# A change to a kernel

A Trainium2 kernel in raw Bass. Each change is traced through the code before it is run; then its result is given, and at the end why.

## The inputs

From the reference program:

~~~python
D_MODEL = 1024
BATCH = 1
SEQ = 512
DEPTH = 2
MEM_LEN = 256
SB_HEADS = 8
SB_HEAD_DIM = 64
SB_WIDTH = SB_HEADS * SB_HEAD_DIM
SB_BLOCK = 128
GDN_HEADS = 4
GDN_HEAD_DIM = 128
GDN_WIDTH = GDN_HEADS * GDN_HEAD_DIM
GDN_CHUNK = 64
CONV_WIDTH = 4
MIX_WIDTH = SB_WIDTH + GDN_WIDTH
OFF_SB = 3 * SB_WIDTH
OFF_GQKV = OFF_SB + 3 * GDN_WIDTH
OFF_GZ = OFF_GQKV + GDN_WIDTH
OFF_GA = OFF_GZ + GDN_HEADS
N_IN = OFF_GA + GDN_HEADS
XATTN_HEADS = 4
XATTN_HEAD_DIM = D_MODEL // XATTN_HEADS
D_FF = 2816
RMS_EPS = 1e-6
L2_EPS = 1e-6
F32 = jnp.float32
HEAD_DIM = 64
D_MIX = D_MODEL
N_HEADS_FOX = D_MIX // (2 * HEAD_DIM)
N_HEADS_DIL = D_MIX // (2 * HEAD_DIM)
D_FOX = N_HEADS_FOX * HEAD_DIM
D_DIL = N_HEADS_DIL * HEAD_DIM
N_IN_2 = 4 * D_FOX + N_HEADS_FOX + 4 * D_DIL
PLE_DIM = 256
ROPE_THETA = 500000.0
ROPE_DIM = HEAD_DIM // 4
DILATED_PATTERNS = ((128, 1), (512, 4), (2048, 16))
BLOCK = 128
EPS = 1e-6
NEG = -1e30
FORGET_BIAS_INIT = 3.0
_drawn_inputs = setup_inputs
def setup_inputs(seed=0):
    out = dict(first_inputs(seed))
    for name, value in second_inputs(seed + 1).items():
        if name != "x":
            out[name + "_2"] = value
    return out
def setup_inputs(seed=0):
    import zlib
    import numpy as np
    out = dict(_drawn_inputs(seed))
    spreads = {}
    factors = {'ffn1_norm': 4.939,
     'sb_out_norm': 4.295,
     'gdn_out_norm': 6.884,
     'xattn_norm': 8.0,
     'mem_norm': 8.0,
     'ffn2_norm': 7.545,
     'final_norm': 3.119,
     'norm_g_2': 3.229,
     'b_f_2': 47.808,
     'qk_norm_g_2': 5.925,
     'ple_norm_g_2': 12.395}
    for name, (base, spread) in spreads.items():
        noise = np.random.default_rng([zlib.crc32(name.encode()), seed]).standard_normal(out[name].shape)
        drawn = base * np.exp(spread * noise) if base else spread * noise
        out[name] = jnp.asarray(drawn.astype(out[name].dtype))
    for name, factor in factors.items():
        out[name] = (out[name] * factor).astype(out[name].dtype)
    return out
~~~

## The kernel

This version passes the check below. Parts that the changes do not touch are left out, as marked.

~~~python
import numpy as np
import concourse.bass as bass
from concourse import mybir
F32 = mybir.dt.float32
F32R = mybir.dt.float32r
I32 = mybir.dt.int32
ALU = mybir.AluOpType
ACT = mybir.ActivationFunctionType
AX = mybir.AxisListType
P = 128
D = 1024
S = 512
M = 256
DEPTH = 2
# ... lines 15 to 40 left out
    at, off = {}, 0
    for name, n in parts:
        at[name] = (off, n)
# ... lines 44 to 57 left out
        at, n = CON[name]
# ... lines 59 to 68 left out
        at = CON["levels"][0] + n * HALF
        c[:, at:at + HALF] = (i // (2 * b) == j // (2 * b)) & (i // b % 2 == 1) & (j // b % 2 == 0)
    at = CON["levels"][0] + (LEVELS - 1) * HALF
# ... lines 72 to 90 left out
        at = CON["dilated"][0] + (TB - 1 - n) * P
# ... lines 92 to 95 left out
class Signal:
    def __init__(self, k, name, count):
        self.sem, self.base = k.semaphore(name), k.claim(name, count)
# ... lines 99 to 121 left out
class Kernel:
    RAWS, HIGHS, BANKS = 3, 2, 4
    PARTS = (4, 2)
    def __init__(self, nc, slabs):
        self.nc, self.slabs = nc, slabs
        self.top = -(-nc.sbuf_base // 64) * 64
        self.counts, self.semaphores = {}, {}
        self.order = []
# ... lines 130 to 133 left out
        raw = self.top
        self.raw = keep("slab_raw", [P, self.RAWS, SLAB])
        self.wl = self.at("slab_lo", [P, self.RAWS, SLAB], raw, F32R)
# ... lines 137 to 154 left out
        self.loaded = [nc.alloc_semaphore(f"slab_loaded_{j}") for j in range(self.RAWS)]
        self.hi_ready = nc.alloc_semaphore("slab_hi_ready")
        self.split_done = nc.alloc_semaphore("slab_split")
# ... lines 158 to 167 left out
        self.act_done = nc.alloc_semaphore("act_applied")
        self.hid_ready = nc.alloc_semaphore("hidden")
        self.hh_ready = nc.alloc_semaphore("hidden_hi")
        self.hl_ready = nc.alloc_semaphore("hidden_lo")
        self.gated = nc.alloc_semaphore("gated")
        self.params_in = nc.alloc_semaphore("params_in")
# ... lines 174 to 179 stand in the diff
        self.first_split = self.gated, self.claim("gated", parts)
    def semaphore(self, name):
        if name not in self.semaphores:
            self.semaphores[name] = self.nc.alloc_semaphore(name)
        return self.semaphores[name]
# ... lines 185 to 187 left out
    def clear(self):
        counting = [*self.loaded, self.hi_ready, self.split_done, self.slab_used, self.half_done,
# ... lines 190 to 196 left out
    def at(self, name, shape, offset, dt=F32):
# ... lines 198 to 204 left out
    def claim(self, what, n=1):
        at = self.counts.get(what, 0)
        self.counts[what] = at + n
        return at
    def c(self, name, lo=0, n=None):
        at, size = CON[name]
        return self.con[:, at + lo:at + lo + (size - lo if n is None else n)]
# ... lines 212 to 215 left out
    def first_load(self, sp, q):
        part, a, b = self.first_parts(0)[q]
        t = slice(a * 2 * P, b * 2 * P)
        sp.dma_start(self.raw[:, 0, t], self.slabs[self.order[0][0]][:, t]).then_inc(self.x_in[a], 16)
    def first_high(self, act, g, q):
# ... lines 221 to 223 left out
        self.nc.scalar.activation(self.wh[:, g, t], self.raw[:, g, t], ACT.Copy) \
            .then_inc(self.hi_ready if part is None else self.first_hi[0], 1)
    def first_low(self, dve, g, q):
        part, a, b = self.first_parts(g)[q]
        t = slice(a * 2 * P, b * 2 * P)
        dve.wait_ge(*((self.hi_ready, g + 1) if part is None else (self.first_hi[0], self.first_hi[1] + part + 1)))
        self.nc.vector.tensor_tensor(self.wl[:, g, t], self.raw[:, g, t], self.wh[:, g, t].bitcast(F32), ALU.subtract) \
            .then_inc(self.split_done if part is None else self.first_split[0], 1)
    def first_ready(self, pe, g, i):
        for part, a, b in self.first_parts(g):
            if i == a:
                pe.wait_ge(*((self.split_done, g + 1) if part is None else (self.first_split[0], self.first_split[1] + part + 1)))
    def load(self, sp, g):
        if g < len(self.order):
            at, w, *half = self.order[g]
            if g >= self.RAWS:
                sp.wait_ge(self.slab_used, g - self.RAWS + 1)
            to, of = self.raw[:, g % self.RAWS, 0:w], self.slabs[at][:, 0:w]
# ... lines 242 to 244 left out
            sp.dma_start(to, of).then_inc(self.loaded[g % self.RAWS], 16)
    def high(self, act, g):
        if g < len(self.order):
            w = self.order[g][1]
            act.wait_ge(self.loaded[g % self.RAWS], 16 * (g // self.RAWS + (g % self.RAWS > 0)))
            if g >= self.HIGHS:
                act.wait_ge(self.slab_used, g - self.HIGHS + 1)
            self.nc.scalar.activation(self.wh[:, g % self.HIGHS, 0:w], self.raw[:, g % self.RAWS, 0:w],
                                      ACT.Copy).then_inc(self.hi_ready, 1)
    def low(self, dve, g):
        if g < len(self.order):
            w = self.order[g][1]
            dve.wait_ge(self.hi_ready, g + 1)
# ... lines 258 to 263 stand in the diff
        dve.wait_ge(self.hi_ready, g + 1)
        ins = self.nc.vector.tensor_tensor(self.wl[:, g % self.RAWS, t], self.raw[:, g % self.RAWS, t],
                                           self.wh[:, g % self.HIGHS, t].bitcast(F32), ALU.subtract)
        if half:
            ins.then_inc(self.split_done, 1)
    def weights(self, g):
        return lambda at, n=P: (self.wh[:, g % self.HIGHS, at:at + n], self.wl[:, g % self.RAWS, at:at + n])
    def wide_weights(self, g, i):
        return tuple(a.rearrange("p (s k c) -> p k s c", s=2, k=KC // 2)[:, i]
                     for a in (self.wh[:, g % self.HIGHS, :], self.wl[:, g % self.RAWS, :]))
    def products(self, out, left, right, start, stop):
        for n, (a, c) in enumerate(((0, 0), (0, 1), (1, 0))):
# ... lines 276 to 310 left out
class NextX:
    ADDS = KC - 1
    def __init__(self, k, x, gain):
        self.k, self.x, self.gain = k, x, gain
        self.x0 = k.claim("x", KC) if x is not None else None
        self.sq0, self.add0 = k.claim("sq", KC), k.claim("adds", self.ADDS)
# ... lines 317 to 319 left out
    def high(self, act, c):
        k = self.k
        k.nc.scalar.activation(self.x[0][:, c, :], k.h[:, c, :], ACT.Copy, scale=self.gain[:, c:c + 1]) \
# ... lines 323 to 329 left out
    def scalar(self, act, c):
        if self.x is not None:
# ... lines 332 to 339 left out
    def add(self, dve, c):
        k, nc = self.k, self.k.nc
        if c >= 1:
# ... lines 343 to 345 left out
            nc.vector.tensor_tensor(k.sumsq[:], k.sumsq[:], k.sq[:, c % 2, :], ALU.add).then_inc(k.sums, 1)
    def vector(self, dve, c):
        if self.x is not None:
            self.low(dve, c)
        self.add(dve, c)
class Norm:
    def __init__(self, k, x, columns=False):
        self.k, self.x, self.columns = k, x, columns
        self.total0 = k.claim("total")
        self.log0 = k.claim("norm_steps", 2 if columns else 1)
        self.ready = k.claim("norms") + 1
# ... lines 357 to 400 left out
class FoldedX(NextX):
# ... lines 402 to 413 left out
    def vector(self, dve, c):
        super().vector(dve, c)
        if c >= 1:
# ... lines 417 to 419 left out
            self.k.nc.vector.tensor_tensor(self.sum2[:], self.sum2[:], self.sq2[:, c % 2, :], ALU.add) \
                .then_inc(self.added.sem, 1)
class FoldedNorm(Side):
    FIRST = 8
    def __init__(self, k, x):
        self.k, self.x = k, x
        self.total0 = k.claim("total")
        self.ready = k.claim("norms") + 1
        self.first, self.logs = k.sq[:, 0, :], k.sq[:, 1, :]
# ... lines 429 to 431 left out
    def norm_tensor(self, pe):
# ... lines 433 to 435 left out
        for n, total in enumerate((k.sumsq, self.x.sum2)):
# ... lines 437 to 441 left out
    def norm_scalar(self, act):
# ... lines 443 to 450 left out
        nc.scalar.activation(self.first, self.logs, ACT.Exp, scale=-0.5).then_inc(self.scaled.sem, 1)
        for n, a in enumerate((k.rstd, k.rcol)):
# ... lines 453 to 457 left out
    def norm_vector(self, dve):
# ... lines 459 to 462 left out
        for n, (a, logs) in enumerate(((k.rstd, self.logs), (k.rcol, self.col_logs[:]))):
            dve.wait_ge(*self.scaled.at(n + 6))
            nc.vector.tensor_tensor(a[:], a[:], logs, ALU.add).then_inc(self.made.sem, 1)
        dve.wait_ge(k.rstd_ready, self.ready)
    def vector(self, dve, s):
# ... lines 468 to 470 left out
        if 0 <= c < KC:
            k.nc.vector.scalar_tensor_tensor(out=k.h[:, c, :], in0=k.h[:, c, :], scalar=k.fin[:, c:c + 1],
                                             in1=self.first, op0=ALU.mult, op1=ALU.mult)
class Run:
    def __init__(self, slabs, at, width, moving, evac, kind="pair", extra=None, before=None):
        self.slabs, self.at, self.width, self.moving, self.evac = slabs, at, width, moving, evac
        self.kind, self.extra, self.before = kind, extra, before
# ... lines 478 to 480 left out
class Project(Stage):
    def __init__(self, k, runs, x=None, norm=None, sides=(), first=False):
        self.k, self.x, self.norm, self.sides, self.first = k, x, norm, list(sides), first
# ... lines 484 to 486 left out
        self.slabs = [(r, i) for r in runs for i in range(r.slabs)]
        self.g0 = k.claim("slab", len(self.slabs))
        self.jobs = []
        for s, (r, i) in enumerate(self.slabs):
            k.order.append((r.at + i - i % 2, r.width, i % 2) if r.kind == "wide" else (r.at + i, r.width))
# ... lines 492 to 494 left out
            elif r.kind == "wide":
                made = [*((k.half_done, k.claim("half") + 1) for n in range(r.moving[2] // P - 1)), ends] if i % 2 else []
            elif r.kind == "tokens" and r.moving[2] == M:
                made = [ends]
            else:
                made = [(k.half_done, k.claim("half") + 1), ends]
            self.jobs.append([Job(k.claim("job"), *m) for m in made])
        for r in runs:
            r.evac.claim(k)
# ... lines 504 to 516 left out
    def scalar(self, act):
        for s, (r, i) in enumerate(self.slabs):
            for side in self.sides:
                side.scalar(act, s)
            if s == 0 and self.norm is not None:
# ... lines 522 to 524 left out
            if (s or not self.first) and not (self.split_later and s == len(self.slabs) - 1):
# ... lines 526 to 528 left out
    def vector(self, dve):
        k = self.k
        for s, (r, i) in enumerate(self.slabs):
            for side in self.sides:
                side.vector(dve, s)
            for n, job in enumerate(self.jobs[s]):
                if s == 0 and n == 0 and self.norm is not None:
# ... lines 536 to 540 left out
            if (s or not self.first) and not (self.split_later and s == len(self.slabs) - 1):
# ... lines 542 to 544 left out
    def tensor(self, pe):
        k = self.k
        for s, (r, i) in enumerate(self.slabs):
            for side in self.sides:
                side.tensor(pe, s)
            early = self.first and s < len(k.PARTS)
            if not early:
                pe.wait_ge(k.split_done, self.g0 + s + 1)
            if r.before is not None:
# ... lines 554 to 557 left out
            fresh = self.x is not None and s == 0
# ... lines 559 to 568 left out
            if s == 0 and self.norm is not None and not self.first:
                self.norm.norm_tensor(pe)
    def pair(self, pe, r, s, fresh, early):
# ... lines 572 to 576 left out
        if fresh:
            for i in range(KC):
# ... lines 579 to 581 left out
                first, last = product(0, i), product(1, i)
        else:
            for i in range(KC):
                if early:
                    k.first_ready(pe, s, i)
                first = product(0, i)
# ... lines 588 to 591 left out
        first.then_inc(k.half_done, 1)
# ... lines 593 to 606 left out
    def wide(self, pe, r, s, i):
# ... lines 608 to 610 left out
        for tb, job in enumerate(jobs):
# ... lines 612 to 634 left out
    def gate(self, pe, r, s, fresh, i):
# ... lines 636 to 639 left out
        def plain(out, t):
# ... lines 641 to 649 left out
        if r.evac.last(i):
            gate(k.ps[:, jobs[0].bank, :]).then_inc(jobs[0].sem, 1)
            for half, (out, t) in enumerate(r.evac.halves(k, jobs)):
                mm = plain(out, t)
# ... lines 654 to 656 left out
        else:
            plain(k.ps[:, jobs[0].bank, :], slice(0, S)).then_inc(jobs[0].sem, 1)
            gate(k.ps[:, jobs[1].bank, :]).then_inc(jobs[1].sem, 1)
class Evacuation:
    def claim(self, k):
        pass
# ... lines 663 to 666 left out
class CopyOut(Evacuation):
    def __init__(self, dest, rows, cols=S, scale=None, then=None):
        self.dest, self.rows, self.cols, self.scale, self.then = dest, rows, cols, scale, then
    def scalar(self, k, act, jobs, n, i):
        if self.then is not None:
# ... lines 672 to 674 left out
    def vector(self, k, dve, jobs, n, i):
        to, of = self.dest[:, 2 * i + n, 0:self.cols], k.ps[:, jobs[n].bank, 0:self.cols]
        if self.scale is None:
# ... lines 678 to 687 left out
        to = self.dest[:, 2 * n:2 * n + 2, i * 2 * P:(i + 1) * 2 * P]
# ... lines 689 to 695 left out
        to = self.dest[:, n, i // 2 * S:(i // 2 + 1) * S]
        k.nc.vector.tensor_scalar(to, k.ps[:, jobs[n].bank, :], self.columns[:, n:n + 1], None, ALU.mult) \
            .then_inc(k.bank_free, 1)
class AddOut(Evacuation):
    def __init__(self, scale, next_x):
        self.scale, self.next_x = scale, next_x
    def chunk(self, jobs, n, i):
        return 2 * i + n if len(jobs) == 2 else i // 2
    def vector(self, k, dve, jobs, n, i):
        h = k.h[:, self.chunk(jobs, n, i), :]
        k.nc.vector.scalar_tensor_tensor(out=h, in0=k.ps[:, jobs[n].bank, :], scalar=self.scale, in1=h,
                                         op0=ALU.mult, op1=ALU.add).then_inc(k.bank_free, 1)
# ... lines 708 to 712 left out
class SwigluOut(Evacuation):
    def __init__(self, hh, hl, silu, hid):
        self.hh, self.hl, self.silu, self.hid = hh, hl, silu, hid
    def claim(self, k):
        self.n0 = k.claim("hidden", FC)
        self.a0 = k.claim("act", FC)
    def vector(self, k, dve, jobs, n, i):
        to = (self.silu, self.hid)[n][:, i % 2, :]
        k.nc.vector.tensor_tensor(to, k.ps[:, jobs[n].bank, :], k.rstd[:], ALU.mult).then_inc(k.bank_free, 1)
    def scalar(self, k, act, jobs, n, i):
# ... lines 723 to 726 left out
        else:
            act.wait_ge(k.hid_ready, self.n0 + i + 1)
            k.nc.scalar.activation(self.hh[:, i, :], self.hid[:, i % 2, :], ACT.Copy).then_inc(k.hh_ready, 1)
# ... lines 730 to 739 left out
class GateOut(Evacuation):
# ... lines 741 to 743 left out
    def claim(self, k):
        self.a0, self.g0 = k.claim("act", KC), k.claim("gated", KC)
        if self.next_x is None:
            self.half_ready = k.claim("half") + 1
            self.mixed0 = k.claim("gated", 2)
    def last(self, i):
        return self.next_x is None and i == KC - 1
# ... lines 751 to 761 left out
    def mix_half(self, k, dve, jobs, i, half):
# ... lines 763 to 766 left out
        k.nc.vector.tensor_tensor(h, h, a, ALU.add).then_inc(k.bank_free, 1)
    def scalar(self, k, act, jobs, n, i):
# ... lines 769 to 773 left out
        if self.next_x is not None:
            act.wait_ge(k.bank_free, jobs[1].n + 1)
            self.next_x.scalar(act, i)
    def finish(self, k, dve, jobs, n, i):
# ... lines 778 to 787 left out
        k.nc.vector.tensor_tensor(h, h, a, ALU.add).then_inc(k.bank_free, 1)
        if self.next_x is not None:
# ... lines 790 to 873 left out
    at, n = PAR1[name]
    return k.par1[:, l, at:at + n]
def par2(k, l, name):
    at, n = PAR2[name]
    return k.par2[:, l, at:at + n]
class HeadNorm(Side):
# ... lines 880 to 912 left out
    def scalar(self, act, s):
        nc, ps = self.k.nc, self.k.ps
        for p, t, a, job in self.turned(s, 3):
# ... lines 916 to 918 left out
            nc.scalar.activation(self.turn_hi[:], a, ACT.Copy).then_inc(self.turn_hi_ready.sem, 1)
        for p, a, job, is_q in self.due(s, 1):
# ... lines 921 to 927 left out
            nc.scalar.activation(self.sq_hi[:], self.buf(p), ACT.Copy).then_inc(self.hi_ready.sem, 1)
# ... lines 929 to 962 left out
    def by_cosine(self, dve, s):
        nc = self.k.nc
        for p, t, a, job in self.turned(s, 4):
# ... lines 966 to 968 left out
            nc.vector.tensor_tensor(a, a, self.sine(p, t), ALU.add).then_inc(self.done.sem, 1)
    def vector(self, dve, s):
# ... lines 971 to 981 left out
        for p, a, job, is_q in self.due(s, 2):
# ... lines 983 to 986 left out
            if job[3] is None:
                dve.wait_ge(*self.normed.at(p + 1))
                dve.sem_inc(self.done.sem, 1)
# ... lines 990 to 1088 left out
class SplitInput(Side):
    def __init__(self, k, src, hi, lo, buf, after):
        self.k, self.src, self.hi, self.lo, self.buf, self.after = k, src, hi, lo, buf, after
# ... lines 1092 to 1096 left out
    def scalar(self, act, s):
        if s == 1:
            act.wait_ge(*self.landed.at(16))
            self.k.nc.scalar.activation(self.hi[:], self.buf[:], ACT.Copy).then_inc(self.hi_ready.sem, 1)
# ... lines 1101 to 1108 left out
UNITS = TB * GD_HEADS
# ... lines 1110 to 1133 left out
class Mixer(Stage):
# ... lines 1135 to 1137 left out
        self.k, self.l, self.x, self.qk, self.v, self.raw, self.z, self.tokens = k, l, x, qk, v, raw, z, tokens
        self.memT, self.mem_gain = memT, gain
        at = hbm(STREAM1, l * SLABS1, "gdn")
# ... lines 1141 to 1155 left out
        self.ident, self.after = (k.at(f"sb_{n}", [P, P], k.sumsq_at + at, F32R) for n, at in (("identity", 0), ("after", 512)))
# ... lines 1157 to 1223 left out
        at = KEY_AT[c][TB - 1 - tb]
# ... lines 1225 to 1290 left out
    def tensor(self, pe):
# ... lines 1292 to 1295 left out
        def scores(p):
            order = ((0, 2), (1, 0), (0, 0), (1, 1), (0, 1), (1, 3), (0, 3), (1, 2))
# ... lines 1298 to 1345 left out
        def slab_ready(s):
            if s >= 1:
                pe.wait_ge(*self.banks_free.at(s))
            pe.wait_ge(k.split_done, self.g0 + s + 1)
# ... lines 1350 to 1364 left out
        pe.wait_ge(k.split_done, self.g0)
# ... lines 1366 to 1534 left out
    def tensor_scan(self, pe):
# ... lines 1536 to 1546 left out
        for c in range(TB):
            if c >= 1:
# ... lines 1549 to 1555 left out
                if c == 1:
                    pe.wait_ge(*self.mem_split.at(1))
                    pe.wait_ge(k.split_done, self.g0 + SB_HEADS + 1)
# ... lines 1559 to 1578 left out
    def scalar(self, act):
        k, nc, g = self.k, self.k.nc, self.gates
        raw, sc = self.raw, self.scores()
# ... lines 1582 to 1612 left out
        nc.scalar.activation(self.ident[:], k.c("ident"), ACT.Copy).then_inc(self.signs.sem, 1)
        nc.scalar.activation(self.after[:], k.c("cumul", 0, P), ACT.Copy, scale=-1e30).then_inc(self.signs.sem, 1)
# ... lines 1615 to 1619 left out
        for p in range(self.PAIRS):
# ... lines 1621 to 1630 left out
            nc.scalar.activation(self.prob[:, 0:3 * S], sc[:, 0:3 * S], ACT.Copy).then_inc(self.turned_copied.sem, 1)
# ... lines 1632 to 1641 left out
            if p >= 1:
                for c in range(4 * p - 4, 4 * p):
                    act.wait_ge(*self.conv_ready.at(c + 1))
                    nc.scalar.activation(raw[:, c, :], self.acc[c % 4], ACT.Silu).then_inc(self.conv_silu.sem, 1)
# ... lines 1646 to 1681 left out
        for c in range(TB):
            act.wait_ge(*self.w_ready.at(c + 1))
            nc.scalar.activation(self.of(self.kbg, c), self.bank(c), ACT.Copy).then_inc(self.w_copied.sem, 1)
# ... lines 1685 to 1703 left out
        to, col = (self.kend, g.kend) if part else (self.kbg, g.bg)
# ... lines 1705 to 1717 left out
    def vector(self, dve):
        k, nc, g = self.k, self.k.nc, self.gates
        raw, ps, sc = self.raw, self.k.ps, self.scores()
# ... lines 1721 to 1945 left out
    def vector_scan(self, dve):
# ... lines 1947 to 1951 left out
        for c in range(TB):
# ... lines 1953 to 1967 left out
            else:
# ... lines 1969 to 1974 left out
                nc.vector.tensor_tensor(then, then, self.bank(2 + c % 2), ALU.add).then_inc(self.state_ready.sem, 1)
# ... lines 1976 to 1981 left out
class GdnNorm(Side):
# ... lines 1983 to 1992 left out
    def scalar(self, act, s):
# ... lines 1994 to 2016 left out
        elif s == 5:
            for c in range(4):
                act.wait_ge(*self.gated.at(c + 1))
                nc.scalar.activation(self.x[0][:, 4 + c, :], self.y[:, c, :], ACT.Copy).then_inc(self.hi_ready.sem, 1)
        elif s == 4:
            act.wait_ge(*self.mixer.normed.at(12))
            for c in range(4):
                nc.scalar.activation(self.x[0][:, c, :], self.mixer.o[:, c, :], ACT.Copy).then_inc(self.mixer.hi_ready.sem, 1)
# ... lines 2025 to 2107 left out
class CrossAttend(Stage):
    TURNED = 6
    def __init__(self, k, slabs, x, queries, to, at, q, kt, v):
        self.k, self.x, self.queries, self.to, self.q, self.kt, self.v = k, x, queries, to, q, kt, v
# ... lines 2112 to 2114 left out
        self.jobs = [[Job(k.claim("job"), k.half_done, k.claim("half") + 1),
                      Job(k.claim("job"), k.slab_used, self.g0 + s + 1)] for s in range(2)]
# ... lines 2117 to 2122 left out
        self.mx, self.nm, self.sm, self.ri = (
            k.scratch(n, [P, B], at + 12288 + 32 * i)
            for i, n in enumerate(("row_max", "minus_row_max", "row_sum", "row_scale")))
# ... lines 2126 to 2144 left out
    def tensor(self, pe):
# ... lines 2146 to 2159 left out
        def slab(s):
            pe.wait_ge(k.split_done, self.g0 + s + 1)
            w = k.weights(self.g0 + s)
            for c, job in enumerate(self.jobs[s]):
# ... lines 2164 to 2213 left out
    def scalar(self, act):
# ... lines 2215 to 2221 left out
        def scale(u):
            act.wait_ge(*self.inv_ready.at(u + 1))
            nc.scalar.activation(self.weights(u), self.weights(u), ACT.Copy, scale=self.col(self.ri, u)) \
# ... lines 2225 to 2231 left out
        def copy_first(h):
# ... lines 2233 to 2235 left out
            nc.scalar.activation(self.pt[:, h % 2, 0, :], ps[:, self.TURNED, :], ACT.Copy) \
              .then_inc(self.pt_first.sem, 1)
        def high(h):
            for c in (2 * h, 2 * h + 1):
                act.wait_ge(*self.y_ready.at(c + 1))
                nc.scalar.activation(self.to[0][:, c, :], k.sq[:, c % 2, :], ACT.Copy).then_inc(self.hi_ready.sem, 1)
# ... lines 2242 to 2255 left out
    def vector(self, dve):
# ... lines 2257 to 2277 left out
        def queries(s):
            for n, job in enumerate(self.jobs[s]):
# ... lines 2280 to 2318 left out
class AttendPairs(Stage):
    TURNED = 4
    OUT = 6
    UNITS = 3
    BLOCKS = ((0, 1), (2,), (3,))
    WIDTH = (384, 384, 512)
    def __init__(self, k, before, heads, slab, gates, to, at, scores, bias, value, table, gate):
        self.k, self.to, self.scores, self.bias, self.value, self.table, self.gate = k, to, scores, bias, value, table, gate
        self.before, self.heads, self.gates, self.n, self.x = before, heads, gates, len(before.slabs), to
        before.split_later = True
# ... lines 2329 to 2331 left out
        k.order.append((slab, SLAB))
        self.g0 = k.claim("slab")
        self.jobs = [Job(k.claim("job"), k.half_done, k.claim("half") + 1),
                     Job(k.claim("job"), k.slab_used, self.g0 + 1)]
        for c, job in enumerate(self.jobs):
# ... lines 2337 to 2339 left out
        self.nm, self.sm, self.ri = (
            k.scratch(n, [P, 8], at + 24576 + 32 * i) for i, n in enumerate(("minus_row_max", "row_sum", "row_scale")))
# ... lines 2342 to 2371 left out
        at = 2 * sum(self.WIDTH[:n]) + c * self.WIDTH[n]
        return self.prob[:, at:at + self.WIDTH[n]]
    def blocks(self, u):
        at = 0
# ... lines 2376 to 2383 left out
    def tensor(self, pe):
        k, nc = self.k, self.k.nc
        units, pairs = HEADS2 * self.UNITS, HEADS2
        def score(u):
# ... lines 2388 to 2390 left out
            for i, (tb, at) in enumerate(self.blocks(u)):
# ... lines 2392 to 2437 left out
        pe.wait_ge(k.split_done, self.g0 + 1)
# ... lines 2439 to 2470 left out
    def scalar(self, act):
# ... lines 2472 to 2482 left out
        def keep(u):
# ... lines 2484 to 2486 left out
            if self.by_scalar(u):
                nc.scalar.activation(self.kept(u, 0), self.half(u, 0), ACT.Copy).then_inc(self.pt_a.sem, 1)
            nc.scalar.activation(self.kept(u, 1), self.half(u, 1), ACT.Copy).then_inc(self.pt_b.sem, 1)
        def high(p):
            act.wait_ge(*self.y_ready.at(p + 1))
            nc.scalar.activation(xh[:, p, :], y[:, p % 2, :], ACT.Copy).then_inc(self.hi_ready.sem, 1)
# ... lines 2493 to 2511 left out
    def vector(self, dve):
# ... lines 2513 to 2515 left out
        def top(u):
# ... lines 2517 to 2520 left out
            for c in range(2):
                for tb, at in self.blocks(u):
                    ins = nc.vector.tensor_tensor_reduce(self.weights(u, c)[:, at], self.bank(u, c)[:, at],
                                                         self.table(u // self.UNITS)[:, S - (tb + 1) * P:S],
                                                         -1.0, 3e38, ALU.add, ALU.min,
# ... lines 2526 to 2555 left out
        for side in self.before.sides:
            if side is not self.heads:
# ... lines 2558 to 2579 left out
class RopeTables(Side):
# ... lines 2581 to 2595 left out
    def vector(self, dve, s):
# ... lines 2597 to 2601 left out
        elif s == 1:
# ... lines 2603 to 2607 left out
            chain(nc.vector.tensor_scalar(turns[:], turns[:], self.MAGIC, None, ALU.add))
            chain(nc.vector.tensor_scalar(turns[:], turns[:], -self.MAGIC, None, ALU.add))
            for c in self.STEPS:
                chain(nc.vector.scalar_tensor_tensor(out=ang[:], in0=turns[:], scalar=-c, in1=ang[:],
                                                     op0=ALU.mult, op1=ALU.add))
# ... lines 2613 to 2616 left out
        elif s == 3:
# ... lines 2618 to 2620 left out
            nc.vector.tensor_scalar(cos, cos, -2.0, 1.0, ALU.mult, ALU.add).then_inc(self.done.sem, 1)
# ... lines 2622 to 2626 left out
class BiasTables:
# ... lines 2628 to 2633 left out
    def make(self, k, dve, chain):
# ... lines 2635 to 2637 left out
        for at in (0, 64):
            half = slice(at, at + 64)
            chain(nc.vector.tensor_tensor(self.pick[half], k.c("ident", at, HEADS2)[half],
                                          k.c("ident", at + 32, HEADS2)[half], ALU.add))
# ... lines 2642 to 2644 left out
class Ffn(Stage):
    HALF, BLOCK, COLS = FC // 2, KC // 2, S // 2
    NORM_AT = 5
    UNITS, LAST = 7, FC + KC
    A11, S1, S2, A12, S3, S4, A22 = range(UNITS)
    def __init__(self, k, name_at, x, gain, next_x, sides=(), first=False):
        self.k, self.x, self.gain, self.next_x, self.first = k, x, gain, next_x, first
# ... lines 2652 to 2659 stand in the diff
            for j in range(half * self.HALF, (half + 1) * self.HALF):
                self.add("plain" if j < self.plain else "seven", j, at_in + j, SLAB)
            for c in range(KC):
                self.add("deep", (c, half), at_out + 2 * c + half, FSLAB)
        self.sevens = [s for s, a in enumerate(self.slabs) if a.kind == "seven"]
        n = len(self.sevens)
        self.n0, self.a0, self.p0 = k.claim("hidden", FC), k.claim("act", FC), k.claim("plain_hidden", self.plain)
# ... lines 2667 to 2678 left out
        self.free = {dt: a[:, self.plain:].rearrange("p j n s -> p (j n) s") for dt, a in self.hid.items()}
# ... lines 2680 to 2682 left out
        self.fifths = k.at("fifth_product", [P, 2, self.COLS], k.xa_at + 6 * 2048)
    def add(self, kind, j, at, width):
        k, g = self.k, self.g0 + len(self.slabs)
        k.order.append((at, width))
        if kind == "plain":
            made = [(k.half_done, k.claim("half") + 1), (k.slab_used, g + 1)]
# ... lines 2689 to 2694 stand in the diff
        return self.sevens.index(s)
    def hidden(self, j, dt=F32R):
        n = j % self.HALF
        return tuple(self.spare[dt][:, 7 + 8 * i, :] if n == self.HALF - 1 else self.hid[dt][:, n, i, :] for i in range(2))
    def group(self, s):
        j = self.slabs[s].j
        return 2 if j == self.plain else (j // self.HALF + j + 1) % 2
    def raw_half(self, a, s, half):
        return a[:, self.slabs[s].g % self.k.RAWS, half * 2 * S:(half + 1) * 2 * S]
# ... lines 2704 to 2719 left out
    def parts(self, s, u, n):
        if u in (self.S2, self.S3, self.S4):
            i = (self.S2, self.S3, self.S4).index(u)
            t = slice(n * P, (n + 1) * P)
            return self.highs(s, 4 + i, 1)[:, t], self.sums(s, F32R)[:, i, t]
        c, half = {self.A11: (0, 0), self.S1: (1, 0), self.A12: (0, 1), self.A22: (1, 1)}[u]
        t = slice((2 * n + c) * P, (2 * n + c + 1) * P)
        return self.highs(s, 2 * half, 2)[:, t], self.raw_half(self.k.wl, s, half)[:, t]
# ... lines 2728 to 2734 left out
    def more(self, s):
        return s or not self.first
    def sync(self, sp):
        for s in range(len(self.slabs)):
            if s == self.LAST + 1:
                for side in self.sides:
# ... lines 2741 to 2746 stand in the diff
        k = self.k
        for s, slab in enumerate(self.slabs):
            for side in self.sides:
                side.tensor(pe, s)
            for job in slab.jobs:
                if job.n >= k.BANKS:
                    pe.wait_ge(k.bank_free, job.n - k.BANKS + 1)
            if slab.kind == "plain":
# ... lines 2755 to 2757 left out
            else:
                self.tensor_deep(pe, s)
    def tensor_plain(self, pe, s):
        k, slab = self.k, self.slabs[s]
        w, (xh, xl) = k.weights(slab.g), k.xa
# ... lines 2763 to 2768 stand in the diff
            for i in range(KC):
                if early:
                    k.first_ready(pe, s, i)
                elif i == self.NORM_AT:
                    self.norm.norm_tensor(pe)
                self.x.input_ready(pe, i)
                first, last = product(0, i), product(1, i)
        else:
            for i in range(KC):
                if early:
                    k.first_ready(pe, s, i)
                first = product(0, i)
# ... lines 2781 to 2784 left out
        first.then_inc(k.half_done, 1)
# ... lines 2786 to 2793 left out
    def tensor_seven(self, pe, s):
        k, n = self.k, self.nth(s)
        gate, up, third = self.banks(s)
        for u, out in enumerate((gate, third, up, gate, up, third, up)):
            if n == 0 and u == self.A11:
                pe.wait_ge(*self.x_lo.at(self.UNITS))
            if u == self.A11:
                pe.wait_ge(*self.unit_lo.at(2 * n + 1))
            elif u == self.S2:
                pe.wait_ge(*self.unit_lo.at(2 * n + 2))
            elif u == self.A12:
                pe.wait_ge(k.split_done, self.slabs[s].g + 1)
            if u == self.S2:
                pe.wait_ge(*self.seeded.at(n + 1))
            elif u == self.S3:
                pe.wait_ge(*self.joined.at(2 * n + 1))
            elif u == self.A22:
                pe.wait_ge(*self.joined.at(2 * n + 2))
            mm = self.tensor_unit(s, u, out, u < self.S2)
            mm.then_inc(self.part.sem if u < self.A22 else k.slab_used, 1)
    def tensor_deep(self, pe, s):
        k, slab = self.k, self.slabs[s]
        c, half = slab.j
        w = k.weights(slab.g)
        pe.wait_ge(k.split_done, slab.g + 1)
# ... lines 2819 to 2824 left out
    def scalar(self, act):
        k = self.k
        for s, slab in enumerate(self.slabs):
# ... lines 2828 to 2832 left out
            if now is not None and slab.kind == "plain":
                self.scalar_enter(act, s)
                continue
            if slab.kind == "plain":
                act.wait_ge(k.bank_free, slab.jobs[0].n + 1)
                a = self.hidden(slab.j, F32)[0]
                k.nc.scalar.activation(a, a, ACT.Silu).then_inc(k.act_done, 1)
# ... lines 2840 to 2845 stand in the diff
            self.scalar_x(act, s, 0)
            if slab.kind != "deep":
                if slab.kind == "plain":
                    act.wait_ge(k.hid_ready, self.p0 + slab.j + 1)
                else:
                    act.wait_ge(k.bank_free, slab.jobs[1].n + 1)
                k.nc.scalar.activation(self.hidden(slab.j)[0], self.hidden(slab.j, F32)[1], ACT.Copy).then_inc(k.hh_ready, 1)
# ... lines 2853 to 2856 left out
            if now is not None:
                self.scalar_seed(act, now)
            if ahead is not None:
                self.scalar_first(act, ahead)
            if now is not None:
                self.scalar_keep(act, now)
            if ahead is not None:
                self.scalar_sums(act, ahead)
            if now is not None:
                self.scalar_silu(act, now, 0)
                self.scalar_silu(act, now, 1)
    def scalar_enter(self, act, s):
        k, slab, now, ahead = self.k, self.slabs[s], s + 1, s + 2
# ... lines 2870 to 2879 left out
        k.nc.scalar.activation(self.hidden(slab.j)[0], product, ACT.Copy).then_inc(k.hh_ready, 1)
        self.scalar_silu(act, now, 0)
        self.scalar_silu(act, now, 1)
    def scalar_ready(self, act, s):
        k, g = self.k, self.slabs[s].g
        act.wait_ge(k.loaded[g % k.RAWS], 16 * (g // k.RAWS + (g % k.RAWS > 0)))
        act.wait_ge(k.slab_used, g - 1)
    def scalar_second(self, act, s):
        k = self.k
        k.nc.scalar.activation(self.highs(s, 2, 2), self.raw_half(k.raw, s, 1), ACT.Copy).then_inc(k.hi_ready, 1)
    def scalar_first(self, act, s):
        k = self.k
        act.wait_ge(*self.summed.at(4 * self.nth(s) + 2))
        k.nc.scalar.activation(self.highs(s, 0, 2), self.raw_half(k.raw, s, 0), ACT.Copy).then_inc(self.unit_hi.sem, 1)
    def scalar_sums(self, act, s):
        act.wait_ge(*self.summed.at(4 * self.nth(s) + 4))
        self.k.nc.scalar.activation(self.highs(s, 4, 3), self.sums(s, F32).rearrange("p n c -> p (n c)"), ACT.Copy) \
            .then_inc(self.unit_hi.sem, 1)
    def scalar_seed(self, act, s):
# ... lines 2899 to 2901 left out
        self.k.nc.scalar.activation(up, gate, ACT.Copy).then_inc(self.seeded.sem, 1)
    def scalar_keep(self, act, s):
        n = self.nth(s)
        act.wait_ge(*self.part.at(6 * n + 2))
        self.k.nc.scalar.activation(self.fifth(s), self.banks(s)[2], ACT.Copy).then_inc(self.kept.sem, 1)
# ... lines 2907 to 2910 left out
        to = self.hidden(self.slabs[s].j, F32)[0][:, half * self.COLS:(half + 1) * self.COLS]
        k.nc.scalar.activation(to, third if half else gate, ACT.Silu).then_inc(k.act_done if half else k.bank_free, 1)
    def scalar_x(self, act, s, part):
        made = {(0, 0): ((self.A11, 1),), (0, 1): ((self.A12, 2), (self.S4, 2)),
                (1, 0): ((self.S3, 3), (self.S1, 4)), (1, 1): ((self.S2, 5), (self.A22, 6))}
        for u, n in made.get((s - self.x_from, part), ()):
            act.wait_ge(*self.x_made.at(n))
            self.k.nc.scalar.activation(self.bh[:, u], self.bx[:, u], ACT.Copy).then_inc(self.x_hi.sem, 1)
    def vector(self, dve):
        k, nc = self.k, self.k.nc
        for s, slab in enumerate(self.slabs):
            now, ahead = self.seven(s + 1), self.seven(s + 2)
            for side in self.sides:
                side.vector(dve, s)
            if s == 0:
                self.norm.norm_vector(dve)
# ... lines 2927 to 2932 stand in the diff
                    nc.vector.tensor_tensor(to, k.ps[:, job.bank, :], k.rstd[:], ALU.mult).then_inc(k.bank_free, 1)
            elif slab.kind == "seven":
# ... lines 2935 to 2943 stand in the diff
                (hh, hl), (silu, product) = self.hidden(slab.j), self.hidden(slab.j, F32)
                if slab.kind == "plain":
                    dve.wait_ge(k.act_done, self.a0 + slab.j + 1)
                    dve.wait_ge(k.bank_free, slab.jobs[1].n + 1)
                    nc.vector.tensor_tensor(product, silu, product, ALU.mult).then_inc(k.hid_ready, 1)
                self.vector_x(dve, s, 1)
# ... lines 2950 to 2953 left out
            if now is not None:
                self.vector_join(dve, now, 0)
            if ahead is not None:
                self.vector_first(dve, ahead)
                self.vector_rests(dve, ahead)
            if now is not None:
                self.vector_join(dve, now, 1)
            if ahead is not None:
                self.vector_second(dve, ahead)
    def vector_enter(self, dve, s):
        k, slab, now, ahead = self.k, self.slabs[s], s + 1, s + 2
        (hh, hl), (silu, product) = self.hidden(slab.j), self.hidden(slab.j, F32)
        for job, to in zip(slab.jobs, (silu, product)):
# ... lines 2967 to 2979 left out
    def vector_add(self, dve, s):
        k, slab = self.k, self.slabs[s]
        h, job = k.h[:, slab.j[0], :], slab.jobs[0]
        dve.wait_ge(job.sem, job.value)
        k.nc.vector.scalar_tensor_tensor(out=h, in0=k.ps[:, job.bank, :], scalar=0.5, in1=h, op0=ALU.mult, op1=ALU.add) \
            .then_inc(k.bank_free, 1)
    def vector_hidden(self, dve, s):
        k, slab = self.k, self.slabs[s]
# ... lines 2988 to 2992 left out
    def vector_sums(self, dve, s):
        k, n, g = self.k, self.nth(s), self.slabs[s].g
        a11, a21 = self.raw_block(k.raw, s, 0, 0), self.raw_block(k.raw, s, 1, 0)
        a12, a22 = self.raw_block(k.raw, s, 0, 1), self.raw_block(k.raw, s, 1, 1)
        s2, s3, s4 = (self.sums(s, F32)[:, i, :].rearrange("p (k n) -> p k n", n=P) for i in range(3))
        dve.wait_ge(k.loaded[g % k.RAWS], 16 * (g // k.RAWS + (g % k.RAWS > 0)))
        dve.wait_ge(k.slab_used, g - 1)
        k.nc.vector.tensor_tensor(s3, a11, a21, ALU.subtract).then_inc(self.summed.sem, 1)
        k.nc.vector.tensor_tensor(a21, a21, a22, ALU.add).then_inc(self.summed.sem, 1)
# ... lines 3002 to 3005 left out
    def vector_first(self, dve, s):
        k = self.k
        dve.wait_ge(*self.unit_hi.at(2 * self.nth(s) + 1))
        k.nc.vector.tensor_tensor(self.raw_half(k.wl, s, 0), self.raw_half(k.raw, s, 0), self.highs(s, 0, 2).bitcast(F32),
# ... lines 3010 to 3014 left out
    def vector_second(self, dve, s):
        k = self.k
        dve.wait_ge(k.hi_ready, self.slabs[s].g + 1)
        k.nc.vector.tensor_tensor(self.raw_half(k.wl, s, 1), self.raw_half(k.raw, s, 1), self.highs(s, 2, 2).bitcast(F32),
                                  ALU.subtract).then_inc(k.split_done, 1)
    def vector_join(self, dve, s, second):
# ... lines 3021 to 3024 left out
        k.nc.vector.tensor_tensor(self.last_quarter(s) if second else third, up, self.fifth(s), ALU.add) \
            .then_inc(self.joined.sem, 1)
    def vector_x(self, dve, s, part):
        k, nc = self.k, self.k.nc
        b11, t1, t2, b21, t3, b22, t4 = (self.bx[:, u] for u in range(self.UNITS))
        at = s - self.x_from, part
        if at[0] == 0:
            self.vector_row(part)
        elif at == (1, 0):
            dve.wait_ge(*self.x_made.at(2))
            nc.vector.tensor_tensor(t3, b22, t1, ALU.subtract).then_inc(self.x_made.sem, 1)
            nc.vector.tensor_tensor(t1, t1, b11, ALU.subtract).then_inc(self.x_made.sem, 1)
        elif at == (1, 1):
            dve.wait_ge(*self.x_made.at(4))
# ... lines 3039 to 3046 stand in the diff
            nc.vector.tensor_tensor(self.bl[:, u], self.bx[:, u], self.bh[:, u].bitcast(F32), ALU.subtract) \
                .then_inc(self.x_lo.sem, 1)
    def vector_row(self, half):
        k = self.k
        first, step = ((self.A11, 1), (self.A12, 2))[half]
        for n in range(self.BLOCK):
            c = half * self.BLOCK + n
            ins = k.nc.vector.scalar_tensor_tensor(
                out=self.bx[:, first:first + step + 1:step, n, :], in0=k.h[:, c, :].rearrange("p (t s) -> p t s", t=2),
                scalar=self.gain[:, c:c + 1], in1=k.rstd[:].rearrange("p (t s) -> p t s", t=2), op0=ALU.mult, op1=ALU.mult)
        ins.then_inc(self.x_made.sem, 1)
class FirstLayer:
    def __init__(self, k, l, memT):
# ... lines 3060 to 3062 left out
        self.raw = k.scratch("gdn_qkv", [P, 12, S], 0)
# ... lines 3064 to 3077 left out
    def ffn(self, name, x, next_x, sides=(), first=False):
        return Ffn(self.k, (self.at(f"{name}_in"), self.at(f"{name}_out")), x, self.gain(f"{name}_norm"), next_x, sides, first)
# ... lines 3080 to 3084 left out
        at = self.at("sb_qk")
# ... lines 3086 to 3089 left out
    def mix(self):
        self.mixer = Mixer(self.k, self.l, self.a, self.qk, self.v, self.raw, self.z[:], self.ab, self.tokens,
# ... lines 3092 to 3113 left out
class SecondLayer:
# ... lines 3115 to 3149 left out
    def mix(self):
# ... lines 3151 to 3153 left out
        def scores(out, p, tb, c, first):
            qk, i = of(p, self.fox_qk, self.dil_qk)
            half = slice(64 * c, 64 * c + 64)
            return k.nc.tensor.matmul(out, qk[half, i, tb * P:(tb + 1) * P], qk[half, 4 + i, 0:(tb + 1) * P],
                                      start=first, stop=False, skip_group_check=True)
# ... lines 3159 to 3161 left out
        def add(out, left, right):
            return k.nc.tensor.matmul(out, left, right, start=False, stop=True, skip_group_check=True)
        def bias(out, p, n, c):
            if p < H // 2:
# ... lines 3166 to 3168 left out
                return add(out, pick.broadcast_to([64, P]), self.key_sum[half, at:at + wide])
# ... lines 3170 to 3185 left out
def build(nc, xT, memT, slabs, par1_in, par2_in, fin, con, pT, pos, out):
# ... lines 3187 to 3191 left out
    first = [FirstLayer(k, l, memT) for l in range(DEPTH)]
# ... lines 3193 to 3195 left out
    for l, layer in enumerate(first):
# ... lines 3197 to 3202 left out
        x = NextX(k, k.xa, first[l + 1].gain("ffn1_norm")) if l + 1 < DEPTH else FoldedX(k, k.xa, 49152)
# ... lines 3204 to 3206 left out
    for l, layer in enumerate(second):
# ... lines 3208 to 3233 left out
        at, n = table[name]
# ... lines 3235 to 3266 left out
    slabs = np.zeros((SLABS + 4, P, SLAB), np.float32)
    at = 0
# ... lines 3269 to 3287 left out
~~~

## The check

Each version is built for the chip and then run in the instruction-level simulator with its race detector on. The run must end, and the outputs must be finite and agree with the reference within bounds. A version can fail by a data race, a semaphore race, a deadlock, NaN or inf, wrong values, a read of memory that it has not written, or a refusal by the build. The simulator fills memory that was never written with NaN and refuses most reads of bytes that still belong to an earlier tile.

## Change 1, to the kernel above

~~~diff
--- before.py
+++ after.py
@@ -174,6 +174,8 @@
         self.const_in = nc.alloc_semaphore("constants_in")
         self.ones_set = nc.alloc_semaphore("ones_set")
         self.stored = nc.alloc_semaphore("stored")
+        self.negated = self.semaphore("slab_negated")
+        self.rest_landed = self.semaphore("slab_rest_landed")
         self.x_in = [nc.alloc_semaphore(f"x_in_{c}") for c in range(KC)]
         parts = sum(self.PARTS) - len(self.PARTS)
         self.first_hi = self.act_done, self.claim("act", parts)
@@ -258,6 +260,19 @@
             self.nc.vector.tensor_tensor(self.wl[:, g % self.RAWS, 0:w], self.raw[:, g % self.RAWS, 0:w],
                                          self.wh[:, g % self.HIGHS, 0:w].bitcast(F32), ALU.subtract) \
                 .then_inc(self.split_done, 1)
+    def negate(self, act, g):
+        w = self.order[g][1]
+        self.nc.scalar.activation(self.wl[:, g % self.RAWS, 0:w], self.raw[:, g % self.RAWS, 0:w], ACT.Copy, scale=-1.0) \
+            .then_inc(self.negated, 1)
+    def rest(self, pool, g, n):
+        at, w = self.order[g]
+        if n:
+            pool.wait_ge(self.rest_landed, 16 * n)
+        pool.wait_ge(self.negated, n + 1)
+        self.nc.gpsimd.dma_start(self.wl[:, g % self.RAWS, 0:w], self.slabs[at][:, 0:w], accum_op=ALU.add) \
+            .then_inc(self.rest_landed, 16)
+    def rest_ready(self, pe, n):
+        pe.wait_ge(self.rest_landed, 16 * (n + 1))
     def low_half(self, dve, g, half):
         w = self.order[g][1] // 2
         t = slice(half * w, (half + 1) * w)
@@ -2652,8 +2667,10 @@
         self.norm, self.sides = Norm(k, x), list(sides)
         for side in self.sides:
             side.of = self
+        self.plain, self.x_from = (5, 1) if first else (4, 0)
+        self.more_from = int(first)
+        self.rest0 = k.claim("rest", self.plain - 2 - self.more_from)
         at_in, at_out = name_at
-        self.plain, self.x_from = (6, 1) if first else (5, 0)
         self.slabs = []
         self.g0 = k.claim("slab", 2 * (self.HALF + KC))
         for half in range(2):
@@ -2689,6 +2706,9 @@
         else:
             made = [(k.slab_used, g + 1)] * (2 if kind == "seven" else 1)
         self.slabs.append(Slab(kind, j, g, [Job(k.claim("job"), *m) for m in made]))
+    def rest_of(self, s):
+        n = s - 2 - self.more_from
+        return self.rest0 + n if 0 <= n and s < self.plain else None
     def seven(self, s):
         return s if s < len(self.slabs) and self.slabs[s].kind == "seven" else None
     def nth(self, s):
@@ -2741,6 +2761,9 @@
                     side.sync(sp)
             self.k.load(sp, self.g0 + s + 3)
     def gpsimd(self, pool):
+        for s, slab in enumerate(self.slabs):
+            if self.rest_of(s) is not None:
+                self.k.rest(pool, slab.g, self.rest_of(s))
         for side in self.sides:
             side.gpsimd(pool)
     def tensor(self, pe):
@@ -2763,6 +2786,8 @@
         early = self.first and s < len(k.PARTS)
         if not early:
             pe.wait_ge(k.split_done, slab.g + 1)
+        if self.rest_of(s) is not None:
+            k.rest_ready(pe, self.rest_of(s))
         def product(c, i):
             return k.products(k.ps[:, slab.jobs[c].bank, :], w((i * 2 + c) * P), (xh[:, i, :], xl[:, i, :]), i == 0, i == KC - 1)
         if s == 0:
@@ -2840,6 +2865,8 @@
             if ahead is None:
                 if self.more(s):
                     k.high(act, slab.g + 2)
+                if self.rest_of(s + 2) is not None:
+                    k.negate(act, slab.g + 2)
             else:
                 self.scalar_ready(act, ahead)
                 self.scalar_second(act, ahead)
@@ -2927,6 +2954,8 @@
             if now is not None and slab.kind == "plain":
                 self.vector_enter(dve, s)
                 continue
+            if s > self.x_from:
+                self.vector_x(dve, s, 0)
             if slab.kind == "plain":
                 for job, to in zip(slab.jobs, self.hidden(slab.j, F32)):
                     dve.wait_ge(job.sem, job.value)
@@ -2935,9 +2964,12 @@
                 self.vector_hidden(dve, s)
             else:
                 self.vector_add(dve, s)
-            self.vector_x(dve, s, 0)
+            if s <= self.x_from:
+                self.vector_x(dve, s, 0)
             if ahead is not None:
                 self.vector_sums(dve, ahead)
+            elif self.rest_of(s + 2) is not None:
+                dve.sem_inc(k.split_done, 1)
             elif self.more(s):
                 k.low(dve, slab.g + 2)
             if slab.kind != "deep":
@@ -3039,8 +3071,8 @@
             nc.vector.tensor_tensor(t2, b22, t1, ALU.subtract).then_inc(self.x_made.sem, 1)
             dve.wait_ge(*self.x_made.at(5))
             nc.vector.tensor_tensor(t4, b21, t2, ALU.subtract).then_inc(self.x_made.sem, 1)
-        rest = {(2, 0): ((self.A11, 1), (self.S3, 4)), (2, 1): ((self.S1, 5), (self.S2, 6), (self.A12, 2)),
-                (3, 0): ((self.S4, 3), (self.A22, 7))}
+        rest = {(2, 0): ((self.A11, 1), (self.A12, 2), (self.S4, 3), (self.S3, 4)),
+                (2, 1): ((self.S1, 5), (self.S2, 6), (self.A22, 7))}
         for u, n in rest.get(at, ()):
             dve.wait_ge(*self.x_hi.at(n))
             dve.wait_ge(*self.x_made.at(6))
~~~

### Trace

1. The diff, hunk by hunk.
- `__init__`: semaphores `slab_negated` and `slab_rest_landed`.
- `negate`: ACT writes `-raw` into `wl[g % 3]`. `rest`: a GpSimd DMA adds the slab from DRAM into the same `wl`. `rest_ready`: PE waits for it.
- `Ffn.__init__`: `plain` goes from 6/5 to 5/4 (first/other); `more_from` and a claim `rest0` are added.
- `rest_of(s)`: an index for plain slabs handled the new way.
- `gpsimd`: the rests are issued before the sides' Pool work.
- `tensor_plain`: waits for `rest_landed`.
- `scalar`: `negate` after `high`.
- `vector`: `vector_x(s, 0)` moves ahead of the evacuation for `s > x_from`; `dve.sem_inc(k.split_done, 1)` stands in for `low`.
- `vector_x`: the seven `bl` units are redistributed over (2,0) and (2,1).

2. Which slabs? Other FFNs: `plain=4`, `more_from=0`, so `rest_of(2)=rest0` and `rest_of(3)=rest0+1`; claim 4-2-0=2. First FFN: `plain=5`, `more_from=1`, so s=3 and 4; claim 5-2-1=2. Claims equal uses. The ACT call uses `rest_of(s + 2)`, giving trips 0,1 or 1,2. In these trips `ahead` is `seven(2)`, `seven(3)` (or 3, 4), all None. `more(s)` is true in each, so `high` always precedes `negate`. Counts match.

3. Values. `high` gives `wh = round(raw)`, `negate` gives `-round(raw)`, and the DMA adds the raw slab, leaving `raw - wh`, what `low` computed. The Trainium skill's DMA page puts accumulate and cast on GpSimd (SWDGE) only, and says a float32r destination always casts; the issue is on `nc.gpsimd`, SBUF and DRAM. Is the slab value rounded before the add? That would give lo = 0. The skill does not state the order of cast and add; this stays a residual doubt. Each destination element is named once, and a row is at most SLAB wide.

4. Is `wl[g % 3]` free when `negate` writes it? Non-first, g = g0+2: `high` waits `slab_used >= g - 1`, so slab g-2 and every earlier one is finished, slab g-3 included. ACT is strict FIFO and `negate` comes after that wait. `raw` landed by the `loaded` wait in `high`. For slab g-3's use of `wl[g % 3]`, closed by `act.wait_ge(self.slab_used, g - self.HIGHS + 1)`.

5. Read-modify-write of the DMA. Its destination was written by ACT, and `pool.wait_ge(self.negated, n + 1)` covers exactly the (n+1)th negate. The previous rest is waited on with `16 * n`, so the semaphore has one DMA in flight. PE waits `16 * (n + 1)`, the full count. After that, nothing touches `wl[g % 3]` until slab g+3, whose split follows a `slab_used` wait. The refill of `raw[g % 3]` waits `slab_used >= g + 1`, which follows PE, which follows the DMA, which follows `negate`'s read of `raw`. Closed.

6. Does PE still have order against `wh`? `low` used to wait `hi_ready`; the bare `sem_inc` does not. PE gets `wh` through rest_landed, negated, and ACT FIFO: `high` completes before `negate`. Closed by `k.rest_ready(pe, self.rest_of(s))`.

7. `dve.sem_inc` is a sequencer operation and can fire before an earlier DVE engine instruction completes. Can it overtake `low(g0+1)` and satisfy PE's wait for slab g0+1? In a non-first trip 0, before the `sem_inc`, `norm_vector` runs and DVE waits both jobs of slab 0. Those jobs need the x chunks and the norm, which depend on DVE work in the previous stage's last trip. Whether that work is issued after `low(g0+1)` depends on omitted lines (2950 to 2953, 542 to 544). In `Ffn` the omitted lines stand after the `low`, where the next x would be served. In later trips, including first-FFN trip 1, the printed chain `hid_ready` by DVE, then ACT's `hh_ready`, passes through work issued after the split, but its DVE wait is omitted. Two successive `sem_inc`s are in sequencer order, and the next engine increment, `vector_second`, is issued later. No printed line shows an overtake.

8. `vector_x` order. ACT emits A11(1), then A12, S4 as 2 and 3, then S3, S1 as 4 and 5, then S2, A22 as 6 and 7 of `x_hi`. The new `rest` pairs are A11-1, A12-2, S4-3, S3-4, then S1-5, S2-6, A22-7. All match. Seven `x_lo` increments remain, matching `x_lo.at(self.UNITS)`. Trip x_from+3 is now the last plain slab (3 or 4), which goes to `vector_enter` and `continue`, so nothing may be left at (3,0); nothing is.

9. Deadlock by the move ahead of evacuation? At (1,0) DVE waits `x_made.at(2)`, made by its own (0,1). At (2,0) it waits `x_hi` 4, from ACT trip x_from+1 part 0. That ACT part needs `bank_free` of that trip's slab and `x_made` 4, both from DVE's earlier trip, and `high`, which needs that slab used by PE. PE needs no evacuation of slab x_from+2. At (2,1) it waits `x_hi` 7, from ACT part 1 of the same earlier trip. No cycle.

10. `vector_sums` for the first seven now runs at trip x_from+2, between (2,0) and (2,1), while S1, S2, A22 of `bx` are unread; formerly every `bx` read preceded it. Does `sums` in group 2 lie over `bx`? The views are left out. The `x_made.at(6)` wait before any `bl` write fits an in-place `bl` over `bx`, which must stay alive for PE, and so would keep `sums` elsewhere. This remains unproved.

11. Groups: j=plain takes 2; the next j is 5 (group 0) or 6 (group 1). Formerly 6 and 7 gave 1 and 0, so alternation holds. `free` starts at `self.plain` and only grows. The slab and job totals stay.

12. Pool order. The rests now precede `side.gpsimd(pool)`. The second rest needs `negated` from ACT trip 1 (2 in the first FFN), which needs DVE evacuation in that trip. A side whose Pool work is awaited in trips 0 to 1 would close a cycle, for instance `act.wait_ge(*self.landed.at(16))` at `s == 1` in `SplitInput`. Whether that class is a side of an FFN, and which engine issues its load, is in omitted lines. Nothing printed puts it there.

13. `clear`: the new names go through `self.semaphore(...)`, the registry that `Signal` uses too. Four FFNs of two rests raise `rest_landed` to 128; `negated` reaches 8. The rest of `clear` is left out.

14. Weighing: no printed line gives a certain fault. The riskiest new access is the accumulating DMA into `wl`, closed by the waits on `negated` and on `16 * (n + 1)`. Residual risks are the Pool order against a side, the bare increment of `split_done`, and the cast before the add. The forecast is that the version passes.

Verdict before the run: it passes the check (chance of passing: 66 in 100).

### Result

The version passed the check.

## Why change 1 passed

A near version failed with a semaphore race:

~~~text
SemaphoreRace: Pool (I-906) increments semaphore 125:slab_rest_landed from 16 to 32 and is not ordered after PE (I-10971)'s wait for it >= 16, which can be met by Pool (I-904) (incremented it to 16) and also by this update: on hardware the wait may pass after either.
~~~

From that version to this one:

~~~diff
--- before.py
+++ after.py
@@ -267,4 +267,6 @@
     def rest(self, pool, g, n):
         at, w = self.order[g]
+        if n:
+            pool.wait_ge(self.rest_landed, 16 * n)
         pool.wait_ge(self.negated, n + 1)
         self.nc.gpsimd.dma_start(self.wl[:, g % self.RAWS, 0:w], self.slabs[at][:, 0:w], accum_op=ALU.add) \
~~~

The change could most easily have broken at `slab_rest_landed`, one semaphore that every accumulating DMA raises by 16. PE waits for `16 * (n + 1)` in `rest_ready`. In this version Pool executes `pool.wait_ge(self.rest_landed, 16 * n)` before it issues DMA n, so the earlier DMA has posted its full 16 before the next can add anything.

The near version lacks those two lines. Its message names Pool I-906, raising the semaphore from 16 to 32, as not ordered after PE I-10971's wait for 16, which I-904 should meet. For the reported pair, the remaining Pool wait, on `negated`, orders the second DMA (I-906) after ACT's write but says nothing of the first (I-904) having landed. The deciding rule is the message's: an increment that a wait does not count, but that could help meet it in place of one that it counts, must be ordered after that wait or after the increments that it counts. The Trainium skill's DMA page gives the chip's reason: engines finish independently, so with two DMAs in flight on one semaphore a threshold can pass on a mixture of their increments, before the first has fully landed.

The data side holds as well: ACT writes `-wh` into `wl` and then signals `negated`, Pool waits for that before the DMA adds the slab, and PE waits for the full count before it reads `wl`. The passing run also shows the resulting values within the check's bounds in the simulator.

The trace in hindsight. The forecast was right. Step 5 decided it: with `16 * n` "the semaphore has one DMA in flight", which is the line the near version lacks.

Step 13 says more than the print shows: it says "`negated` reaches 8" and "Four FFNs of two rests raise `rest_landed` to 128"; `SecondLayer` prints no FFN, and with DEPTH = 2 and the names `ffn1_norm` and `ffn2_norm` four FFNs is an inference, so the totals are likely rather than shown.

The pass settles, for the simulator, step 10's doubt over `sums` and step 12's over Pool order. On step 3's doubt over cast before add it shows only that the outputs stay within the check's bounds, which are not printed, so the order of cast and add is not established. Steps 7, 10, 12 and 13 rested on left-out lines. Step 7's bare `sem_inc` on the chip is not run.

To carry over. When several DMAs raise one semaphore and a consumer waits for intermediate multiples of 16, check that each DMA is ordered after the previous one's full count or after the consumer's wait for it.
